# A change to a kernel

A Trainium2 kernel in raw Bass. Each change is traced through the code before it is run; then its result is given, and at the end why.

## The inputs

From the reference program:

~~~python
D_MODEL = 1024
BATCH = 1
SEQ = 512
DEPTH = 2
N_MEM = 256
HEAD_DIM = 64
MIX_WIDTH = 3 * D_MODEL // 4
MIX_HEADS = MIX_WIDTH // HEAD_DIM
MEM_HEADS = 4
MEM_WIDTH = MEM_HEADS * HEAD_DIM
NSA_KV_GROUPS = 4
NSA_GROUP_SIZE = MIX_HEADS // NSA_KV_GROUPS
KV_WIDTH = NSA_KV_GROUPS * HEAD_DIM
CMP_BLOCK = 32
CMP_STRIDE = 16
CMP_HIDDEN = 2 * HEAD_DIM
SEL_BLOCK = 64
SEL_TOPN = 16
WINDOW = 512
NSA_Q_BLOCK = 64
FORCE_SCORE = 1.0e4
NSA_IN = MIX_WIDTH + 6 * KV_WIDTH + 3 * MIX_HEADS + MEM_WIDTH
DECAY_LORA = 64
ICLR_LORA = 64
GATE_LORA = 160
RW_SHIFT = 3 * MIX_WIDTH + DECAY_LORA + ICLR_LORA + GATE_LORA
RW_IN = RW_SHIFT + MEM_WIDTH
GN_EPS = 64e-5
FFN_HIDDEN = -(-8 * D_MODEL // (3 * 256)) * 256
N_NSA = (DEPTH + 1) // 2
N_RWKV = DEPTH // 2
RMS_EPS = 1e-6
NEG_INF = -1e30
DEPTH_2 = 1
MEM_LEN = 256
D_MIX = D_MODEL
SSD_DIM = D_MIX // 2
SSD_HEAD_DIM = 64
SSD_HEADS = SSD_DIM // SSD_HEAD_DIM
SSD_GROUPS = 2
SSD_STATE = 64
CONV_K = 4
CHUNK = 128
SB_HEAD_DIM = 64
def setup_inputs(seed=0):
    out = dict(first_inputs(seed))
    for name, value in second_inputs(seed + 1).items():
        if name != "x":
            out[name + "_2"] = value
    return out
def setup_inputs(seed=0):
    import zlib
    import numpy as np
    out = dict(_drawn_inputs(seed))
    spreads = {}
    factors = {'norm_mem': 7.57,
     'rw_w2': 8.0,
     'rw_k_k': 2.924,
     'rw_lnx_b': 5.107,
     'norm_mix_g_2': 2.809,
     'conv_b_2': 4.397,
     'ssd_norm_g_2': 6.049,
     'sb_norm_g_2': 5.12,
     'norm_xa_g_2': 8.0,
     'norm_mem_g_2': 8.0,
     'norm_ff_g_2': 10.319,
     'final_g_2': 8.081}
    for name, (base, spread) in spreads.items():
        noise = np.random.default_rng([zlib.crc32(name.encode()), seed]).standard_normal(out[name].shape)
        drawn = base * np.exp(spread * noise) if base else spread * noise
        out[name] = __import__('jax').numpy.asarray(drawn.astype(out[name].dtype))
    for name, factor in factors.items():
        out[name] = (out[name] * factor).astype(out[name].dtype)
    return out
~~~

## The kernel

This version passes the check below. Parts that the changes do not touch are left out, as marked.

~~~python
import math
from contextlib import ExitStack
import numpy as np
import concourse.bass as bass
from concourse import mybir
F32 = mybir.dt.float32
F16 = mybir.dt.float16
BF16 = mybir.dt.bfloat16
ALU = mybir.AluOpType
ACT = mybir.ActivationFunctionType
AX = mybir.AxisListType
P = 128
D = 1024
KC = D // P
# ... lines 15 to 43 left out
AHEAD = 2
# ... lines 45 to 49 left out
NBANK = 4
# ... lines 51 to 66 left out
        self.n, self.bank, self.eng, self.order = n, n % NBANK, eng, order
        self.split = None
def block_stack(nc, a, out, upto=None):
    ctx = ExitStack()
    with ctx:
        def sb(name, shape, dt=F32):
# ... lines 73 to 116 left out
        bank = [banks[:, i, :] for i in range(8)]
# ... lines 118 to 127 left out
        acc_full = sem("acc_full")
        evac_v = sem("evac_v")
        evac_a = sem("evac_a")
        consts = sem("consts")
# ... lines 132 to 153 left out
        cmp_pt = sem("cmp_pt")
        cmp_ptv = sem("cmp_ptv")
# ... lines 156 to 167 left out
        qk_lo = sem("qk_lo")
# ... lines 169 to 183 left out
        att_scores = sem("att_scores")
        att_max = sem("att_max")
        att_exp = sem("att_exp")
# ... lines 187 to 190 left out
        att_turned = sem("att_turned")
        att_copied = sem("att_copied")
        att_pv = sem("att_pv")
        att_out = sem("att_out")
# ... lines 195 to 287 left out
        for nm in ("norm1", "norm_mem", "norm2"):
            vrow(nm, a[nm].rearrange("l (k p) -> (l k) p", p=P), 2 * KC)
        for nm in ("final_norm", "final_g_2"):
            vrow(nm, a[nm].rearrange("(k p) -> k p", p=P), KC)
        for nm in ("norm_mix_g_2", "norm_xa_g_2", "norm_mem_g_2", "norm_ff_g_2"):
            vrow(nm, a[nm].rearrange("l (k p) -> (l k) p", p=P), KC)
        for nm in ("ssd_norm_g_2", "sb_norm_g_2"):
            vrow(nm, a[nm].rearrange("l (k p) -> (l k) p", p=P), 4)
        vrow("rw_mu", a["rw_mu"][:, 0:20 * P].rearrange("l (k p) -> (l k) p", p=P), 20)
        for nm in ("rw_w0", "rw_a0", "rw_k_k", "rw_k_a", "rw_lnx_w", "rw_lnx_b"):
# ... lines 298 to 366 left out
        nsa_jobs, cmp_jobs = [], []
# ... lines 368 to 412 left out
        nsa_q, nsa_rest = nsa_jobs, []
# ... lines 414 to 426 left out
        nsa_jobs = nsa_q + nsa_rest
        cmp_bank = lambda i, e: bank[4 + 2 * e + i // 2][:, i % 2 * 6 * NCMP:i % 2 * 6 * NCMP + 6 * NCMP]
        cmp_turns = [range(0, 4), range(4, 8), range(8, H1)]
# ... lines 430 to 439 left out
        groups = []
        att_stage = {}
        nout = [0]
# ... lines 443 to 459 left out
        for c in range(6):
            ob = bank[6 + c % 2]
            heads = [6 * (c // 3) + c % 3, 6 * (c // 3) + 3 + c % 3]
            for i in QORDER:
                for kind, (kT_, v_) in enumerate(((ksT, vs), (kwT, vw))):
                    N = (i + 1) * P
                    dd = dist[:, (TT - 1 - i) * P:S]
                    g0 = (1 + kind) * H1 + heads[0]
                    group((20, 22, 24, 6), (40, 42, 48), N=N, gates=[gates[:, i, g0 + 3 * w:g0 + 3 * w + 1] for w in range(2)],
                          first=([(ob[s_, :], vcb[:, h // R1, :], PTc[0:NCMP, h, :]) for h, s_ in zip(heads, sides)]
                                 if i == QORDER[0] and kind == 0 else None),
                          units=[dict(q=[x[s_, c, i * P:i * P + P] for x in qT], k=[x[s_, c // 3, 0:N] for x in kT_], D=dd,
                                      o=ob[s_, i * P:i * P + P], start=False, slope=slopes[h],
# ... lines 473 to 476 left out
        def mem_groups(l, qm, pb, ptb, out_banks):
            for c in range(2):
                ob = out_banks[c]
                for i in range(TT):
                    group(pb, ptb, N=M, gates=None, first=None, ob=(i == 0), copy_v=False,
                          units=[dict(slope=1.0, q=qm[hf * HD:hf * HD + HD, c, i * P:i * P + P], k=kmT[l][hf * HD:hf * HD + HD, c, :],
                                      D=zeros[:, :], o=ob[hf * HD:hf * HD + HD, i * P:i * P + P], start=True,
                                      v=[vm[l][:, t, (2 * c + hf) * HD:(2 * c + hf + 1) * HD] for t in range(2)])
                                 for hf in range(2)],
# ... lines 486 to 491 stand in the diff
            for c0 in range(0, D, per_panel):
                w = columns(w_dram, c0, per_panel, k)
                for c in range(per_panel // P):
                    t, mm, v = feature_tile(w, c * P, P, h, "v", k=k)
                    jobs.append((t, mm, (c0 // P) + c, v))
            return jobs
        def residual_half(w_dram, h, k, hf):
            ts = [tile("v") for _ in range(4)]
# ... lines 500 to 505 left out
        wo_jobs = [None, []]
        wo_jobs[0] = []
# ... lines 508 to 521 left out
        def swiglu(l):
            nm = deferred(xT, hF, ("norm2", l * KC), [acc_a], rows=rsb[:, :])
# ... lines 524 to 612 left out
        wo_jobs[1], wo_early = [], []
        of_mix = lambda p_, k: mix[p_][:, k, :] if k < JP else hT[p_][:, k, :]
        for c0 in range(0, D, M):
            w = columns(a["w_o"][1], c0, M)
            for c in range(M // P):
# ... lines 618 to 620 left out
                prods = lambda ks: [(w[a_][:, k, c * P:c * P + P], of_mix(b_, k), w, k) for k in ks
# ... lines 622 to 702 left out
        n2b = deferred(xT, hF, ("norm_xa_g_2", 0), [acc_a], eps_col=1, rows=rsb[:, :])
        qx = blk(0, 4)
        xq_jobs = []
        for b in range(2):
            w = columns(a["w_xq_2"][0], b * M, M)
            for c in range(2):
                t, mm, v = feature_tile(w, c * P, P, hF, "v")
                xq_jobs.append((t, mm, qx[:, 2 * b + c, :], v, P ** -0.5))
        att_stage["xa"] = [len(groups)]
        for h in range(XH):
            ob = bank[6 + h % 2]
            for i2 in range(2):
                group((8, 10, 12, 20), (14, 16, 18), N=M, gates=None, first=None, ob=(i2 == 0), copy_v=False,
                      units=[dict(slope=1.0, q=qx[:, h, i * P:i * P + P], k=kxT[:, h, :], D=zeros[:, :], o=ob[:, i * P:i * P + P],
                                  start=True, v=[vx[:, t, h * P:h * P + P] for t in range(2)])
# ... lines 718 to 723 stand in the diff
        for b in range(16):
            w = columns(a["w_ff1_2"][0], b * M, M)
            for c in range(2):
                t, mm, v = feature_tile(w, c * P, P, hF, "v")
# ... lines 728 to 731 left out
        out_sb = blk(0, 4, D)
        out_tiles = [(tile("va"[i // TT]), i % TT, i // TT) for i in range(2 * TT)]
        for (t, _, _), b in zip(out_tiles[TT:], (4, 6, 7, out_tiles[0][0].bank)):
# ... lines 735 to 744 left out
        def read_out(eng, ts):
            for e, s_ in (("v", evac_v), ("a", evac_a)):
                n = [t.order for t in ts if t.eng == e]
                if n:
                    eng.wait_ge(s_, max(n) + 1)
        def done(t):
            return evac_v if t.eng == "v" else evac_a
        def splits_until(m, now):
            while m >= len(splits):
                m -= 1
            while m > now and splits[m]["n"] - NSLOT > splits[now]["n"]:
                m -= 1
            return m
# ... lines 758 to 771 left out
        jobs_of = lambda jobs: [j[0] for j in jobs]
        block = ctx.enter_context(nc.Block())
        @block.sync
        def _(sp):
# ... lines 776 to 790 left out
        def _(pool):
# ... lines 792 to 815 left out
            pool.nop().then_inc(consts, 1)
            def sums(dn, kn=None):
# ... lines 818 to 856 left out
            pool.nop().then_inc(consts, 1)
            def attention(name):
                for g in groups[att_stage[name][0]:att_stage[name][1]]:
                    p_ = g["P"][1][:, 0:g["N"]]
                    pool.wait_ge(att_share, g["n"] + 1)
                    if g["gates"] is None:
                        nc.gpsimd.tensor_scalar(p_, p_, g["st"][:, 3, 1:2], None, ALU.mult).then_inc(att_weight_p, 1)
                    else:
                        nc.gpsimd.tensor_scalar(p_, p_, g["st"][:, 3, 1:2], g["gates"][1], ALU.mult, ALU.mult).then_inc(att_weight_p, 1)
            attention("nsa")
            pool.wait_ge(att_max, att_stage["nsa"][1])
# ... lines 868 to 870 left out
            pool.nop().then_inc(consts, 1)
# ... lines 872 to 874 left out
            for c in range(2):
                pool.wait_ge(att_hi, mem1[4 * c + 3]["out0"] + 1)
                nc.gpsimd.tensor_tensor(h_lo[:, 6 + c, :], qm1[:, c, :], h_hi[:, 6 + c, :], ALU.subtract).then_inc(att_out, 1)
# ... lines 878 to 895 left out
            pool.nop().then_inc(consts, 1)
# ... lines 897 to 928 left out
            sums(nsb)
            sums(n2b)
            attention("xa")
            sums(n2c)
            sums(n2f, KC - 1)
        @block.tensor
        def _(pe):
            mm = nc.tensor.matmul
            seen = set()
            def opened(t):
                if t.n >= NBANK:
                    read_out(pe, [tiles[t.n - NBANK]])
            def arrived(w):
                if w["n"] not in seen:
                    seen.add(w["n"])
                    if "m" in w:
# ... lines 945 to 953 stand in the diff
                        if nm is not None and (nm["j"], p[3]) not in seen:
                            seen.add((nm["j"], p[3]))
                            if p[3] < nm["k"]:
                                pe.wait_ge(nm["sem"], nm["c"] + p[3] + 1)
                        last = mm(v, p[0], p[1], start=(i == 0), stop=(i == len(prods) - 1))
                last.then_inc(acc_full, 1)
            def turned(t, views):
                opened(t)
                for v, src in views:
                    last = nc.tensor.transpose(v, src, ident[0:src.shape[0], 0:src.shape[0]])
                last.then_inc(acc_full, 1)
# ... lines 965 to 974 left out
            def gemm(jobs, nm=None, sums=None, at=0, then={}):
                for n, j in enumerate(jobs):
                    products(j[0], j[1], nm)
                    if n == at and sums is not None:
                        row_sums(sums)
                    if n in then:
                        then[n]()
            def split_sum(halves, h0):
                for hf, ts, ps, h in halves:
                    if hf == 1 and halves is ffn[1][2]:
                        gemm(mem2_jobs, mem2_norm, mem2_norm)
                    for t in ts:
                        opened(t)
                    for w, k0, kk in ps:
                        arrived(w)
                        if hf == 0:
                            pe.wait_ge(hid_lo, h0 + k0 + kk)
                        for c, t in enumerate(ts):
# ... lines 993 to 996 left out
                            if w is ps[-1][0]:
                                last.then_inc(acc_full, 1)
                        if w is not ps[-1][0]:
                            last.then_inc(panel_read, 1)
            def scored(units):
                if not isinstance(units[0][1], list):
                    for o, q, k in units:
                        last = mm(o, q, k, start=True, stop=True)
                    return last
                for i, (a_, b_) in enumerate(((0, 0), (0, 1), (1, 0))):
# ... lines 1007 to 1020 stand in the diff
                    pe.wait_ge(att_weight_p, n + 1)
                    if n:
                        pe.wait_ge(att_copied, n)
                        if groups[n - 1]["copy_v"]:
                            pe.wait_ge(att_copied_v, groups[n - 1]["copies_v"])
                    for w in range(2):
                        for t in range(g["N"] // P):
                            last = nc.tensor.transpose(bank[4 + w][:, t * P:t * P + P], g["P"][w][:, t * P:t * P + P], ident[:])
                    last.then_inc(att_turned, 1)
                def values(g):
# ... lines 1031 to 1034 left out
                    if g["ob"] and g["out0"] >= 2:
                        pe.wait_ge(att_out, g["out0"] - 1)
                    more = dict(skip_group_check=True)
# ... lines 1038 to 1040 left out
                    nt = g["N"] // P
                    turns = [(w, t) for w in range(2) for t in range(nt)]
                    if g["units"][0]["o"].shape[0] == HD:
                        turns.sort(key=lambda wt: wt[1])
                    for w, t in turns:
                        u = g["units"][w]
                        last = mm(u["o"], u["v"][t], g["PT"][w][:, t * P:t * P + P], start=(u["start"] and t == 0),
# ... lines 1048 to 1059 stand in the diff
            for k, t in enumerate(x_tiles):
                if k == KC // 2:
                    pe.wait_ge(vec_in, 16 * len(vec_dmas))
                    vb = bank[vec_tile.bank]
# ... lines 1064 to 1066 left out
            pe.wait_ge(consts, 1)
            gemm(nsa_q, n1a, n1a, NBANK - 1)
            gemm(cmp_jobs)
            arrived(mem_panel)
# ... lines 1071 to 1074 left out
            for j in range(2):
                w, t = cmp_panels[j], cmp_hid[j]
                opened(t)
                arrived(w)
# ... lines 1079 to 1082 left out
                last.then_inc(acc_full, 1)
            gemm(mem_jobs[0], mem_norm[0], mem_norm[0])
            gemm(mem_jobs[1], mem_norm[1])
            for j in range(2):
# ... lines 1087 to 1098 left out
                last.then_inc(acc_full, 1)
            pe.wait_ge(d_root, mem_norm[0]["r"] + 1)
            def cmp_scores():
                pe.wait_ge(kcb_split, 1)
                pe.wait_ge(qk_lo, 6)
                for i in range(TT):
                    for x in range(6):
                        last = scored([(cmp_bank(i, e)[:, x * NCMP:x * NCMP + NCMP],
# ... lines 1107 to 1109 left out
            def cmp_turned(xs):
                pe.wait_ge(cmp_w, 1)
                for x in xs:
                    if x >= 4:
                        pe.wait_ge((cmp_pt, cmp_ptv)[x % 2], (x - 4) // 2 + 1)
                    for i in range(TT):
# ... lines 1116 to 1133 stand in the diff
                    products(g_[0], g_[1], nm)
                    if j == 0:
                        row_sums(nm)
                    products(u_[0], u_[1])
                if f is ffn[1]:
                    arrived(mem2_panel)
# ... lines 1140 to 1149 left out
            def lora(j):
# ... lines 1151 to 1155 left out
                products(t["w"], [(b_("w"), [(lw[0:64, s_], lo[0:64, :], None)])])
                products(t["a"], [(b_("a"), [(lw[64:128, s_], lo[64:128, :], None)])])
                products(t["g"], [(b_("g"), [(lw[:, MIX + j * P:MIX + j * P + P], lo2, None),
                                             (lw2[:, j * P:j * P + P], lo3[0:32, :], None)])])
            def mem_scores(g):
# ... lines 1161 to 1163 left out
                pe.wait_ge(att_exp, n)
                scored([(g["s"][w], u["q"], u["k"]) for w, u in enumerate(g["units"])]).then_inc(att_scores, 1)
            def mem_turn(g):
# ... lines 1167 to 1172 left out
                        last = nc.tensor.transpose(bank[6][:, w * M + t * P:w * M + t * P + P], g["P"][w][:, t * P:t * P + P], ident[:])
                last.then_inc(att_turned, 1)
            def mem_values(g):
# ... lines 1176 to 1179 left out
                for t in range(2):
                    for w, u in enumerate(g["units"]):
                        last = mm(u["o"], u["v"][t], g["PT"][w][:, t * P:t * P + P], start=(t == 0), stop=(t == 1),
                                  skip_group_check=True)
# ... lines 1184 to 1312 left out
            pe.wait_ge(att_out, groups[att_stage["mem1"][1] - 1]["out0"] + 1)
# ... lines 1314 to 1319 left out
            for t, sums_, _, v in wo_jobs[1][0:EARLY]:
                for i, p in enumerate(sums_[0][1]):
                    last = mm(v, p[0], p[1], start=False, stop=(i == 3 * JP - 1), skip_group_check=True)
                last.then_inc(acc_full, 1)
# ... lines 1324 to 1328 left out
            def ssd_tokens():
# ... lines 1330 to 1336 left out
                mm(bank[ac_tile.bank][:, 32:64], ones[:], small[:, 1, :], start=True, stop=True).then_inc(acc_full, 1)
                for g, t in enumerate(gram_tiles):
# ... lines 1339 to 1342 left out
                    last.then_inc(acc_full, 1)
# ... lines 1344 to 1346 left out
            pe.wait_ge(consts, 4)
# ... lines 1348 to 1355 left out
            def ssd_out(c):
# ... lines 1357 to 1365 left out
                for h in (0, 5, 2, 7, 4, 1, 6, 3) if c else ():
                    gs = slice(h // 4 * HD, h // 4 * HD + HD)
                    last = mm(yo(h), SST[gs, h % 4, :], CT[c % 2][gs, (h % 4) * P:(h % 4) * P + P], start=False, stop=True,
                              skip_group_check=True)
# ... lines 1370 to 1425 left out
            pe.wait_ge(ssd_root, 1)
            pe.wait_ge(sf_y, TT)
            n3 = [j[0].bank for j in wout_jobs[0]].index(3)
            if n3 == 0:
# ... lines 1430 to 1440 stand in the diff
                pe.wait_ge(d_hi, n2f["c"] + 4 * kh + 4)
                for k in range(4):
                    last = nc.tensor.transpose(bank[t.bank][:, k * P:k * P + P], yT[:, kh * 4 + k, tt * P:tt * P + P], ident[:])
                last.then_inc(acc_full, 1)
            for t, tt, kh in out_tiles[0:TT]:
                opened(t)
# ... lines 1447 to 1450 left out
            read_out(pe, [out_tiles[0][0]])
            turned_out(*out_tiles[-1])
        @block.scalar
        def _(act):
# ... lines 1455 to 1457 left out
            def split_to(m):
                while at[0] <= m:
                    w = splits[at[0]]
                    act.wait_ge(landed[w["slot"]], w["level"])
                    if at[0] >= NSPLIT:
                        act.wait_ge(*splits[at[0] - NSPLIT]["read"])
                    A(w_hi[:, at[0] % NSPLIT, 0:w["size"]], wring[:, w["slot"], 0:w["size"]], ACT.Copy).then_inc(split_hi, 1)
                    at[0] += 1
            def tile_in(t):
                if t.split is not None:
                    split_to(splits_until(t.split + AHEAD, t.split))
                act.wait_ge(acc_full, t.n + 1)
            def copy_out(t, dst, v, scale=1.0):
                tile_in(t)
                A(dst, v, ACT.Copy if isinstance(scale, float) else ACT.Identity, scale=scale).then_inc(evac_a, 1)
            nsquare = [0]
            def high(dn, k):
                if k == 0 and dn is n1a:
                    read_out(act, [vec_tile])
                A(dn["dst"][0][:, k, 0:dn["n"]], dn["src"][:, k, 0:dn["n"]], ACT.Identity, scale=dgain(dn, k)).then_inc(d_hi, 1)
            def square(dn, k):
                for i, acc in enumerate(dn["accs"]):
# ... lines 1480 to 1486 left out
                    A(to, dn["src"][:, k, 0:dn["n"]], ACT.Square,
                      scale=col(dn["gains"][0], k) if i else 1.0).then_inc(d_sq, 1)
# ... lines 1489 to 1510 left out
            def added(jobs):
                def ready(k):
                    t = jobs[k][0]
                    split_to(splits_until(t.split + AHEAD, t.split))
                    act.wait_ge(evac_v, t.order + 1)
                return ready
            def added_split(halves):
                def ready(k):
                    if k % 4 == 0:
                        for w, _, _ in halves[k // 4][2]:
                            split_to(splits_until(w["m"] + AHEAD, w["m"]))
                    act.wait_ge(evac_v, halves[k // 4][1][k % 4].order + 1)
                return ready
            def by_token(t, dst, v, tts, c0=0):
                tile_in(t)
                for i, tt in enumerate(tts):
                    last = A(dst[:, i, :], v[:, i, :], ACT.Identity, scale=rcol[:, c0 + tt:c0 + tt + 1])
                last.then_inc(evac_a, 1)
            def plain(jobs, then={}, n0=0):
                nlist = n0
                for i, (t, _, dst, v, sc) in enumerate(jobs):
                    split_to(splits_until(t.split + AHEAD, t.split))
                    if isinstance(dst, list):
                        act.wait_ge(evac_v, t.order + 1)
                        A(dst[0], tzs[:, nlist % 2, :], ACT.Copy if isinstance(sc, float) else ACT.Identity, scale=sc).then_inc(qk_hi, 1)
                        nlist += 1
                    elif t.eng == "a":
# ... lines 1538 to 1554 stand in the diff
                    if n >= 3:
                        act.wait_ge(att_pv, n - 2)
                    for w in range(1 if g["copy_v"] else 2):
                        last = A(g["PT"][w][:, 0:g["N"]], bank[4 + w][:, 0:g["N"]], ACT.Copy)
                    last.then_inc(att_copied, 1)
                def output(g):
                    if g["evac"] is not None:
# ... lines 1562 to 1568 stand in the diff
                    if i - TO_VALUES >= g0:
                        output(groups[i - TO_VALUES])
            def exp_ln():
                nc.scalar.preload_act_table_set("natural_log_exp_and_others")
# ... lines 1573 to 1578 left out
            def scaled(k):
                read_out(act, [x_tiles[k]])
# ... lines 1581 to 1607 left out
            prepare(mem_norm[0], lambda k: read_out(act, [mem_tiles[k // 2]]))
            prepare(mem_norm[1], lambda k: None)
            split_to(mem_jobs[0][0][0].split)
            for j in range(2):
                act.wait_ge(gelu_in, j + 1)
                A(ctmp[:], ctmp[:], ACT.Exp, scale=-2.0 * math.sqrt(2.0 / math.pi)).then_inc(gelu_exp, 1)
            m = mem_jobs[0][0][0].split
            split_to(splits_until(m + AHEAD, m))
            root(mem_norm[0]).then_inc(d_root, 1)
            plain(mem_jobs[0] + mem_jobs[1])
            act.wait_ge(d_root, 1)
            def gates_exp():
                act.wait_ge(gate_exp_in, 1)
                A(gates[:], gates[:], ACT.Exp, scale=-1.0).then_inc(gate_exp, 1)
            def cmp_exp():
                act.wait_ge(cmp_u, 1)
                A(CU[:], CU[:], ACT.Exp).then_inc(cmp_e, 1)
            def cmp_copies(xs):
                for x in xs[0::2]:
                    act.wait_ge(cmp_t, x + 1)
                    A(PTc[0:NCMP, cmp_head(x), :], bank[4 + x % 4][0:NCMP, :], ACT.Copy).then_inc(cmp_pt, 1)
            m = gate_job[0].split
# ... lines 1630 to 1641 stand in the diff
                A(hid[0][:, j, :], hraw[1][:, j % 2, :], ACT.Copy).then_inc(hid_hi, 1)
            def swiglu_act(f, jw):
                nm, jobs, halves, h0, then = f
                prepare(nm, added(jw))
                root(nm).then_inc(d_root, 1)
                for g_, u_, j in jobs:
                    t = g_[0]
                    split_to(splits_until(t.split + AHEAD, t.split))
# ... lines 1650 to 1655 left out
                if f is ffn[1]:
# ... lines 1657 to 1659 left out
                    prepare(mem2_norm, lambda k: read_out(act, [mem2_tiles[k // 2]]))
                ready = added_split(halves)
                for k in range(KC):
                    if k == 4 and f is ffn[1]:
                        m = mem2_jobs[0][0].split
# ... lines 1665 to 1699 left out
            def lora(j):
                t, to = rp_tiles[j], (bonT[:, j, :], bT[:, j, :])
                for i, (n, c0) in enumerate((("w", 0), ("a", 6))):
                    tile_in(t[n])
                    A(to[i], bank[t[n].bank][:], ACT.Exp, scale=-1.0, bias=ncols[:, c0 + j:c0 + j + 1]).then_inc(evac_a, 1)
# ... lines 1705 to 1712 left out
            def mem_copy(g):
                n = g["n"]
                act.wait_ge(att_turned, n + 1)
# ... lines 1716 to 1718 left out
            def mem_probs(g):
                n = g["n"]
                if n - mem1[0]["n"] >= 3:
                    act.wait_ge(att_turned, n - 2)
                act.wait_ge(att_max, n + 1)
                for w in range(2):
                    last = A(g["P"][w], g["s"][w], ACT.Exp, scale=-1.0,
                             bias=g["st"][:, 0, w:w + 1], accum_out=g["st"][:, 2, w:w + 1])
                last.then_inc(att_exp, 1)
            def rp_squares(j):
# ... lines 1729 to 1731 left out
                A(tmp[j][1], kT7[:, j, :], ACT.Square, scale=col("rw_k_k", j)).then_inc(rp_square, 1)
            def rp_factors(j):
# ... lines 1734 to 1736 left out
                A(t2_, t2_, ACT.Exp, scale=-0.5).then_inc(rp_root, 1)
# ... lines 1738 to 1740 left out
                A(t3_, bonT[:, j, :], ACT.Exp, scale=S0).then_inc(rp_exp, 1)
# ... lines 1742 to 1758 left out
            for i, (t, _, dst, v, j, m) in enumerate(rw_jobs):
                split_to(splits_until(t.split + AHEAD, t.split))
                if j is not None:
                    act.wait_ge(evac_v, t.order + 1)
                    A(dst, tzr[0:m, n % 2, :], ACT.Identity, scale=omu[0:m, j:j + 1]).then_inc(shifted, 1)
# ... lines 1764 to 1770 left out
            act.wait_ge(att_out, mem1[-1]["out0"] + 1)
# ... lines 1772 to 1774 left out
            def gn_logs(d):
                act.wait_ge(gn_sum, d + 1)
                A(chunk(bT, d), jn(bank[7][:, 0:384]), ACT.Ln, scale=1.0 / HD, bias=eps[:, 2:3]).then_inc(gn_log, 1)
            def gn_roots(d):
                act.wait_ge(gn_log, d + 1)
                A(chunk(bT, d), chunk(bT, d), ACT.Exp, scale=-0.5).then_inc(gn_root, 1)
# ... lines 1781 to 1783 left out
            for c in range(NCH + 1):
# ... lines 1785 to 1799 left out
                for l in range(1, 6):
# ... lines 1801 to 1804 left out
                    if c == 0:
                        for j in ((0,), (1,), (2,), (3,), (4, 5))[l - 1]:
                            act.wait_ge(gn_shift, j + 1)
                            A(gT[:, j, :], gT[:, j, :], ACT.Copy, scale=col("rw_lnx_w", j)).then_inc(gn_gain, 1)
# ... lines 1809 to 1827 left out
            A(rcol[:, 4:8], rcol[:, 4:8], ACT.Exp, scale=-0.5).then_inc(nf_root, 1)
# ... lines 1829 to 1834 left out
            for n, (t, _, dst, v, c) in enumerate(conv_jobs):
                split_to(splits_until(t.split + AHEAD, t.split))
                act.wait_ge(evac_v, t.order + 1)
                A(dst, tz2[:, n % 2, :], ACT.Identity, scale=col("conv_w_2", 18 + c), bias=col("conv_b_2", c)).then_inc(conv_a, 1)
# ... lines 1839 to 1843 left out
            def ssd_steps():
# ... lines 1845 to 1847 left out
                A(small[:, 2, :], small[:, 2, :], ACT.Ln, bias=eps[:, 3:4]).then_inc(sd_a, 1)
# ... lines 1849 to 1851 left out
            def ssd_decays():
                act.wait_ge(sd_v, 2)
                A(small[:, 3:5, :], small[:, 3:5, :], ACT.Exp).then_inc(sd_a, 1)
            plain(qkv_jobs, {0: ssd_steps, 3: ssd_tokens, 4: ssd_decays})
            def soft(u):
                act.wait_ge(sb_min, u + 1)
                A(SPv(u), SPv(u), ACT.Exp).then_inc(sb_exp, 1)
                act.wait_ge(sb_exp, u + 1)
                A(SPv(u), SPv(u), ACT.Ln, bias=eps[:, 3:4]).then_inc(sb_ln, 1)
            def ssd_er(H):
# ... lines 1862 to 1864 left out
                A(ER[H % 2], bank[0], ACT.Exp).then_inc(sc_er, 1)
# ... lines 1866 to 1876 left out
            for u in range(4 * NP):
# ... lines 1878 to 1887 left out
                if u == 13:
                    act.wait_ge(ssd_sum, 1)
                    link(A(rsb[:, :], bank[0], ACT.Ln, scale=1.0 / SD, bias=eps[:, 1:2]))
                    A(rsb[:, :], rsb[:, :], ACT.Exp, scale=-0.5).then_inc(ssd_root, 1)
# ... lines 1892 to 1900 left out
                if u == 15:
                    for k in range(4):
                        act.wait_ge(ssd_scaled, k + 1)
                        A(h_hi[:, k, :], zT[:, k, :], ACT.Identity, scale=col("ssd_norm_g_2", k)).then_inc(ssd_cast, 1)
# ... lines 1905 to 1907 left out
                A(WTv(u), Zv(u), ACT.Exp).then_inc(sb_weight, 1)
# ... lines 1909 to 1913 left out
            square(nsb, 3)
            for t, _, _, _ in wout_jobs[0]:
                split_to(splits_until(t.split + AHEAD, t.split))
            root(nsb).then_inc(d_root, 1)
# ... lines 1918 to 1925 stand in the diff
            for n, (t, _, j, v) in enumerate(ff1_jobs):
                split_to(splits_until(t.split + AHEAD, t.split))
                hidden(2 * FT + n)
            prepare(n2f, added_split(ff2_halves))
            root(n2f).then_inc(d_root, 1)
            act.wait_ge(d_root, n2f["r"] + 1)
            for t, tt, kh in out_tiles:
                if t.eng == "a":
                    tile_in(t)
                    A(out_sb[:, tt, kh * 512:kh * 512 + 512], bank[t.bank][:], ACT.Identity,
                      scale=rcol[:, tt:tt + 1]).then_inc(evac_a, 1)
        @block.vector
        def _(dve):
# ... lines 1939 to 1941 left out
            def split_to(m):
                while at[0] <= m:
                    w = splits[at[0]]
                    sl = at[0] % NSPLIT
                    dve.wait_ge(split_hi, at[0] + 1)
                    V.tensor_tensor(w_lo[:, sl, 0:w["size"]], wring[:, w["slot"], 0:w["size"]], w_hi[:, sl, 0:w["size"]],
                                    ALU.subtract).then_inc(split_lo, 1)
                    at[0] += 1
            def tile_in(t):
                if t.split is not None:
                    split_to(splits_until(t.split + AHEAD, t.split))
                dve.wait_ge(acc_full, t.n + 1)
            def copy_out(t, dst, v, scale=1.0):
# ... lines 1955 to 1957 left out
                else:
                    V.tensor_scalar(dst, v, scale, None, ALU.mult).then_inc(evac_v, 1)
# ... lines 1960 to 1969 left out
            def plain(jobs, rows=rsb[:, :], c0=0, then={}, n0=0):
                back = None
                for i, (t, _, dst, v, sc) in enumerate(jobs):
                    split_to(splits_until(t.split + AHEAD, t.split))
                    if isinstance(dst, list):
                        n = n0 if back is None else back[0] + 1
                        if n >= 2:
                            dve.wait_ge(qk_lo, n - 1)
                        tile_in(t)
                        V.scalar_tensor_tensor(tzs[:, n % 2, :], v, 1.0 / HS, rows, ALU.mult, ALU.mult).then_inc(evac_v, 1)
                        if back is not None:
                            qk_rest(*back)
                        back = (n, dst, sc)
                    elif t.eng == "v":
                        tile_in(t)
                        if isinstance(sc, range):
                            by_token(t, dst, v, sc, c0)
                        else:
                            V.scalar_tensor_tensor(dst, v, (sc or 1.0) / HS, rows, ALU.mult, ALU.mult).then_inc(evac_v, 1)
                    if back is not None and not isinstance(dst, list):
                        qk_rest(*back)
                        back = None
                    if i in then:
                        then[i]()
                if back is not None:
                    qk_rest(*back)
            def qk_rest(n, dst, sc):
                dve.wait_ge(qk_hi, n + 1)
                V.scalar_tensor_tensor(dst[1], tzs[:, n % 2, :], sc, dst[0], ALU.mult, ALU.subtract).then_inc(qk_lo, 1)
            def add_residual(jobs, dn):
                for t, _, k, v in jobs:
# ... lines 2001 to 2005 left out
            def add_half(half, dn, scale=1.0):
                hf, ts, ps, h = half
                for w, _, _ in ps:
                    split_to(splits_until(w["m"] + AHEAD, w["m"]))
                for c, t in enumerate(ts):
                    tile_in(t)
                    x_ = xT[:, 4 * hf + c, :]
                    V.scalar_tensor_tensor(x_, bank[t.bank][:], scale, x_, ALU.mult, ALU.add).then_inc(evac_v, 1)
                    if c and dn is not None:
                        low(dn, 4 * hf + c - 1)
                if dn is not None:
                    low(dn, 4 * hf + 3)
            def hidden(n):
# ... lines 2019 to 2034 stand in the diff
                    if g["n"] >= 3:
                        dve.wait_ge(att_weight_p, g["n"] - 2)
                    V.reciprocal(st[:, 3, :], st[:, 2, :]).then_inc(att_share, 1)
                    dve.wait_ge(att_share, g["n"] + 1)
                    p_ = g["P"][0][:, 0:g["N"]]
                    if g["gates"] is None:
                        V.tensor_scalar(p_, p_, st[:, 3, 0:1], None, ALU.mult).then_inc(att_weight, 1)
                    else:
                        V.tensor_scalar(p_, p_, st[:, 3, 0:1], g["gates"][0], ALU.mult, ALU.mult).then_inc(att_weight, 1)
                def copy(g):
                    if g["copy_v"]:
                        dve.wait_ge(att_turned, g["n"] + 1)
                        if g["n"] >= 3:
                            dve.wait_ge(att_pv, g["n"] - 2)
                        V.tensor_copy(g["PT"][1][:, 0:g["N"]], bank[5][:, 0:g["N"]]).then_inc(att_copied_v, 1)
                def output(g):
                    if g["evac"] is not None:
                        dve.wait_ge(att_hi, g["out0"] + 1)
# ... lines 2053 to 2059 stand in the diff
                    if g0 <= i - TO_TURN < g1:
                        copy(groups[i - TO_TURN])
                    if i - TO_VALUES >= g0:
                        output(groups[i - TO_VALUES])
# ... lines 2064 to 2078 left out
            split_to(splits_until(AHEAD, 0))
# ... lines 2080 to 2090 left out
            def placed(n):
                t, _, dst, v, c = cmp_jobs[n]
# ... lines 2093 to 2145 left out
            def gates_in():
                t, _, v = gate_job
# ... lines 2148 to 2151 left out
            def cmp_peaks():
# ... lines 2153 to 2155 left out
                dve.wait_ge(consts, 2)
# ... lines 2157 to 2180 left out
            def cmp_copies(xs):
                for x in xs[1::2]:
                    dve.wait_ge(cmp_t, x + 1)
                    V.tensor_copy(PTc[0:NCMP, cmp_head(x), :], bank[4 + x % 4][0:NCMP, :]).then_inc(cmp_ptv, 1)
            gates_in()
            plain(nsa_rest, then={1: cmp_peaks, 2: cmp_shifted, 4: cmp_weights,
                                  6: lambda: cmp_copies(cmp_turns[0]), 7: lambda: cmp_copies(cmp_turns[1]),
# ... lines 2188 to 2195 stand in the diff
                nm, jobs, halves, h0, then = f
                for g_, u_, j in jobs:
                    tile_in(g_[0])
                    if j == 0:
                        dve.wait_ge(d_root, nm["r"] + 1)
# ... lines 2201 to 2217 left out
                add_half(halves[0], then)
# ... lines 2219 to 2230 left out
            def mix_shifted(n):
                _, _, dst, _, j, m = shift_jobs[n]
# ... lines 2233 to 2235 left out
            def mem_shape(g):
                dve.wait_ge(att_scores, g["n"] + 1)
# ... lines 2238 to 2240 left out
                last.then_inc(att_max, 1)
            def mem_weigh(g):
                st = g["st"]
                dve.wait_ge(att_exp, g["n"] + 1)
                dve.wait_ge(att_weight_p, g["n"] - 2)
                V.reciprocal(st[:, 3, :], st[:, 2, :]).then_inc(att_share, 1)
                dve.wait_ge(att_share, g["n"] + 1)
                V.tensor_scalar(g["P"][0], g["P"][0], st[:, 3, 0:1], None, ALU.mult).then_inc(att_weight, 1)
# ... lines 2249 to 2305 left out
            for i, (t, _, dst, v, j, m) in enumerate(rw_jobs):
                tile_in(t)
                if i == 0:
                    dve.wait_ge(d_root, n1b["r"] + 1)
                    dve.wait_ge(consts, 3)
# ... lines 2311 to 2459 left out
            t, _, v = dt_job
# ... lines 2461 to 2492 left out
            dve.wait_ge(consts, 4)
# ... lines 2494 to 2566 left out
            for t, _, k, v in wout_jobs[0]:
# ... lines 2568 to 2570 left out
            for n, (t, _, k, v) in enumerate(wout_jobs[1]):
# ... lines 2572 to 2575 left out
                V.tensor_tensor(xT[:, k, :], xT[:, k, :], tzo[:, n % 2, :], ALU.add).then_inc(evac_v, 1)
                if k:
                    low(n2b, k - 1)
            low(n2b, KC - 1)
# ... lines 2580 to 2589 stand in the diff
                if n == 0:
                    dve.wait_ge(d_root, n2c["r"] + 1)
                if j >= 2:
                    dve.wait_ge(hid_lo, 2 * FT + j - 1)
# ... lines 2594 to 2626 left out
~~~

## The check

Each version is built for the chip and then run in the instruction-level simulator with its race detector on. The run must end, and the outputs must be finite and agree with the reference within bounds. A version can fail by a data race, a semaphore race, a deadlock, NaN or inf, wrong values, a read of memory that it has not written, or a refusal by the build. The simulator fills memory that was never written with NaN and refuses most reads of bytes that still belong to an earlier tile.

## Change 1, to the kernel above

~~~diff
--- before.py
+++ after.py
@@ -486,6 +486,11 @@
                           evac=(ob, 6 + c) if i == TT - 1 else None)
         mem_groups(0, qmT, (20, 22, 24, 6), (40, 42, 48), bank[6:8])
         att_stage["nsa"].append(len(groups))
+        AHEAD_SCORES = 2
+        def first_banks(name):
+            for i in range(AHEAD_SCORES):
+                groups[att_stage[name][0] + i]["s"] = [bank[4 + 2 * i + w] for w in range(2)]
+        first_banks("nsa")
         def residual(w_dram, h, k):
             jobs = []
             per_panel = PANEL // k
@@ -718,6 +723,7 @@
                              for i in (2 * i2, 2 * i2 + 1)],
                       evac=(ob, h) if i2 == 1 else None)
         att_stage["xa"].append(len(groups))
+        first_banks("xa")
         wxo_jobs = residual(a["w_xo_2"][0], hT, 4)
         n2c = deferred(xT, hF, ("norm_ff_g_2", 0), [acc_a], eps_col=1, rows=rsb[:, :])
         ff1_jobs = []
@@ -945,9 +951,11 @@
                         pe.wait_ge(split_lo, w["m"] + 1)
                     else:
                         pe.wait_ge(landed[w["slot"]], w["level"])
-            def products(t, sums, nm=None):
+            def products(t, sums, nm=None, between=None):
                 opened(t)
-                for v, prods in sums:
+                for x, (v, prods) in enumerate(sums):
+                    if x and between is not None:
+                        between()
                     for i, p in enumerate(prods):
                         if p[2] is not None:
                             arrived(p[2])
@@ -1007,14 +1015,28 @@
                     for o, q, k in units:
                         last = mm(o, q[a_], k[b_], start=(i == 0), stop=(i == 2))
                 return last
-            def attention(name):
+            def scores(g):
+                n = g["n"]
+                if n >= 2:
+                    pe.wait_ge(att_exp, n - 1)
+                last = scored([(g["s"][w][:, 0:g["N"]], u["q"], u["k"]) for w, u in enumerate(g["units"])])
+                last.then_inc(att_scores, 1)
+            def begun(job, name, np_, outs):
+                t, sums_, _, v = job
+                pe.wait_ge(att_exp, max(g["n"] for g in groups[0:att_stage[name][1]] if g["n"] % 2 == t.bank // 2) + 1)
+                pe.wait_ge(att_out, outs)
+                opened(t)
+                for i, p in enumerate(sums_[0][1][0:np_]):
+                    arrived(p[2])
+                    mm(v, p[0], p[1], start=(i == 0), stop=False, skip_group_check=True)
+            def finished(job, np_):
+                t, sums_, _, v = job
+                rest = sums_[0][1][np_:]
+                for i, p in enumerate(rest):
+                    last = mm(v, p[0], p[1], start=False, stop=(i == len(rest) - 1), skip_group_check=True)
+                last.then_inc(acc_full, 1)
+            def attention(name, at=0, drain=[]):
                 g0, g1 = att_stage[name]
-                def scores(g):
-                    n = g["n"]
-                    if n >= 2:
-                        pe.wait_ge(att_exp, n - 1)
-                    last = scored([(g["s"][w][:, 0:g["N"]], u["q"], u["k"]) for w, u in enumerate(g["units"])])
-                    last.then_inc(att_scores, 1)
                 def turn(g):
                     n = g["n"]
                     pe.wait_ge(att_weight, n + 1)
@@ -1048,12 +1070,14 @@
                                   stop=(t == nt - 1), **more)
                     last.then_inc(att_pv, 1)
                 for i in range(g0, g1 + TO_VALUES):
-                    if i < g1:
+                    if g0 + at <= i < g1:
                         scores(groups[i])
                     if i - TO_VALUES >= g0:
                         values(groups[i - TO_VALUES])
                     if g0 <= i - TO_TURN < g1:
                         turn(groups[i - TO_TURN])
+                    if 0 <= i - g1 < len(drain):
+                        drain[i - g1]()
             pe.wait_ge(ident_ready, 1)
             arrived(x_panels[0])
             arrived(x_panels[1])
@@ -1116,18 +1140,25 @@
                         last = nc.tensor.transpose(bank[4 + x % 4][0:NCMP, i * P:i * P + P], CU[:, i * H1 + x, :], ident[:])
                     last.then_inc(cmp_t, 1)
             gemm([gate_job])
-            gemm(nsa_rest, then={1: cmp_scores, 6: lambda: cmp_turned(cmp_turns[0]),
+            def first_scores():
+                read_out(pe, jobs_of(nsa_jobs[0:-1]))
+                pe.wait_ge(qk_lo, sum(isinstance(j[2], list) for j in nsa_jobs))
+                pe.wait_ge(consts, 2)
+                pe.wait_ge(cmp_pt, 6)
+                pe.wait_ge(cmp_ptv, 6)
+                for g in groups[0:AHEAD_SCORES]:
+                    scores(g)
+            gemm(nsa_rest[0:-1], then={1: cmp_scores, 6: lambda: cmp_turned(cmp_turns[0]),
                                  7: lambda: cmp_turned(cmp_turns[1]), 8: lambda: cmp_turned(cmp_turns[2])})
+            products(nsa_rest[-1][0], nsa_rest[-1][1], None, first_scores)
             if upto == "nsa":
                 return
             read_out(pe, jobs_of(nsa_jobs))
-            pe.wait_ge(qk_lo, sum(isinstance(j[2], list) for j in nsa_jobs))
-            pe.wait_ge(consts, 2)
-            pe.wait_ge(cmp_pt, 6)
-            pe.wait_ge(cmp_ptv, 6)
-            attention("nsa")
+            attention("nsa", AHEAD_SCORES, [lambda n=n: begun(wo_jobs[0][n], "nsa", 18, 6) for n in range(NBANK)])
             pe.wait_ge(att_out, groups[att_stage["nsa"][1] - 1]["out0"] + 1)
-            gemm(wo_jobs[0])
+            for j in wo_jobs[0][0:NBANK]:
+                finished(j, 18)
+            gemm(wo_jobs[0][NBANK:])
             def swiglu_pe(f):
                 nm, jobs, halves, h0, then = f
                 for g_, u_, j in jobs:
@@ -1430,11 +1461,17 @@
                 pe.wait_ge(sb_out, NP)
             gemm(wout_jobs[0], nssd, then={n3 - 1: lambda: pe.wait_ge(sb_out, NP)})
             gemm(wout_jobs[1], nsb, nsb)
-            gemm(xq_jobs, n2b, n2b)
+            def xa_scores():
+                read_out(pe, jobs_of(xq_jobs[0:1]))
+                for g in groups[att_stage["xa"][0]:att_stage["xa"][0] + AHEAD_SCORES]:
+                    scores(g)
+            gemm(xq_jobs, n2b, n2b, then={2: xa_scores})
             read_out(pe, jobs_of(xq_jobs))
-            attention("xa")
+            attention("xa", AHEAD_SCORES, [lambda n=n: begun(wxo_jobs[n], "xa", 9, nout[0] - 1) for n in range(NBANK)])
             pe.wait_ge(att_out, nout[0])
-            gemm(wxo_jobs)
+            for j in wxo_jobs[0:NBANK]:
+                finished(j, 9)
+            gemm(wxo_jobs[NBANK:])
             gemm(ff1_jobs, n2c, n2c)
             split_sum(ff2_halves, 2 * FT)
             def turned_out(t, tt, kh):
@@ -1538,17 +1575,17 @@
                         by_token(t, dst, v, sc)
                     if i in then:
                         then[i]()
-            def attention(name):
+            def probs(g):
+                n = g["n"]
+                if n >= 4:
+                    act.wait_ge(att_turned, n - 3)
+                act.wait_ge(att_max, n + 1)
+                for w in range(2):
+                    last = A(g["P"][w][:, 0:g["N"]], g["s"][w][:, 0:g["N"]], ACT.Exp, scale=-1.0,
+                             bias=g["st"][:, 0, w:w + 1], accum_out=g["st"][:, 2, w:w + 1])
+                last.then_inc(att_exp, 1)
+            def attention(name, at=0):
                 g0, g1 = att_stage[name]
-                def probs(g):
-                    n = g["n"]
-                    if n >= 4:
-                        act.wait_ge(att_turned, n - 3)
-                    act.wait_ge(att_max, n + 1)
-                    for w in range(2):
-                        last = A(g["P"][w][:, 0:g["N"]], g["s"][w][:, 0:g["N"]], ACT.Exp, scale=-1.0,
-                                 bias=g["st"][:, 0, w:w + 1], accum_out=g["st"][:, 2, w:w + 1])
-                    last.then_inc(att_exp, 1)
                 def copy(g):
                     n = g["n"]
                     act.wait_ge(att_turned, n + 1)
@@ -1562,7 +1599,7 @@
                         act.wait_ge(att_pv, g["n"] + 1)
                         A(h_hi[:, g["evac"][1], :], g["evac"][0][:], ACT.Copy).then_inc(att_hi, 1)
                 for i in range(g0, g1 + TO_VALUES):
-                    if i < g1:
+                    if g0 + at <= i < g1:
                         probs(groups[i])
                     if g0 <= i - TO_TURN < g1:
                         copy(groups[i - TO_TURN])
@@ -1630,12 +1667,10 @@
             split_to(splits_until(m + AHEAD, m))
             plain(nsa_rest, {0: gates_exp, 3: cmp_exp,
                              6: lambda: cmp_copies(cmp_turns[0]), 7: lambda: cmp_copies(cmp_turns[1]),
-                             8: lambda: cmp_copies(cmp_turns[2])}, len(nsa_q))
+                             8: lambda: (cmp_copies(cmp_turns[2]), [probs(g) for g in groups[0:AHEAD_SCORES]])}, len(nsa_q))
             if upto == "nsa":
                 return
-            m = wo_jobs[0][0][0].split
-            split_to(splits_until(m + AHEAD, m))
-            attention("nsa")
+            attention("nsa", AHEAD_SCORES)
             def hidden(n):
                 j = n % FT if n < 2 * FT else n - 2 * FT
                 act.wait_ge(hid_f32, n + 1)
@@ -1918,8 +1953,6 @@
             prepare(n2b, added(wout_jobs[1]))
             root(n2b).then_inc(d_root, 1)
             plain(xq_jobs)
-            m = wxo_jobs[0][0].split
-            split_to(splits_until(m + AHEAD, m))
             attention("xa")
             prepare(n2c, added(wxo_jobs))
             root(n2c).then_inc(d_root, 1)
@@ -2019,16 +2052,16 @@
                 j = n % FT if n < 2 * FT else n - 2 * FT
                 dve.wait_ge(hid_hi, n + 1)
                 V.tensor_tensor(hid[1][:, j, :], hraw[1][:, j % 2, :], hid[0][:, j, :], ALU.subtract).then_inc(hid_lo, 1)
-            def attention(name):
+            def shape(g):
+                n = g["n"]
+                N = g["N"]
+                dve.wait_ge(att_scores, n + 1)
+                for w, u in enumerate(g["units"]):
+                    last = V.tensor_tensor_reduce(g["s"][w][:, 0:N], g["s"][w][:, 0:N], u["D"], -u["slope"], 3.0e38,
+                                                  ALU.add, ALU.min, g["st"][:, 0, w:w + 1])
+                last.then_inc(att_max, 1)
+            def attention(name, at=0):
                 g0, g1 = att_stage[name]
-                def shape(g):
-                    n = g["n"]
-                    N = g["N"]
-                    dve.wait_ge(att_scores, n + 1)
-                    for w, u in enumerate(g["units"]):
-                        last = V.tensor_tensor_reduce(g["s"][w][:, 0:N], g["s"][w][:, 0:N], u["D"], -u["slope"], 3.0e38,
-                                                      ALU.add, ALU.min, g["st"][:, 0, w:w + 1])
-                    last.then_inc(att_max, 1)
                 def weigh(g):
                     st = g["st"]
                     dve.wait_ge(att_exp, g["n"] + 1)
@@ -2053,7 +2086,7 @@
                         b_, c = g["evac"]
                         V.tensor_tensor(h_lo[:, c, :], b_[:], h_hi[:, c, :], ALU.subtract).then_inc(att_out, 1)
                 for i in range(g0, g1 + TO_VALUES):
-                    if i < g1:
+                    if g0 + at <= i < g1:
                         shape(groups[i])
                     if g0 <= i - 1 < g1:
                         weigh(groups[i - 1])
@@ -2188,8 +2221,6 @@
                                   8: lambda: cmp_copies(cmp_turns[2])}, n0=len(nsa_q))
             if upto == "nsa":
                 return
-            m = wo_jobs[0][0][0].split
-            split_to(splits_until(m + AHEAD, m))
             attention("nsa")
             add_residual(wo_jobs[0], ffn[0][0])
             def swiglu_dve(f):
@@ -2580,10 +2611,8 @@
             m = xq_jobs[0][0].split
             split_to(splits_until(m + AHEAD, m))
             dve.wait_ge(d_root, n2b["r"] + 1)
-            plain(xq_jobs)
-            m = wxo_jobs[0][0].split
-            split_to(splits_until(m + AHEAD, m))
-            attention("xa")
+            plain(xq_jobs, then={2: lambda: [shape(g) for g in groups[att_stage["xa"][0]:att_stage["xa"][0] + AHEAD_SCORES]]})
+            attention("xa", AHEAD_SCORES)
             add_residual(wxo_jobs, n2c)
             for n, (t, _, j, v) in enumerate(ff1_jobs):
                 tile_in(t)
~~~

### Trace

1. Hunks in order.
   - `first_banks` moves the scores of the first two groups of "nsa" and "xa" to banks 4,5 and 6,7.
   - `products` gains `between`.
   - On PE, `scores` moves out of `attention`; `begun` and `finished` split an output job; `attention` gains `at` and a `drain` list.
   - The PE nsa call hoists two scores into the last `nsa_rest` job, with four drains (18 products, `att_out` 6) and four `finished`.
   - The PE xa call hoists two scores after `xq_jobs[2]`, with four drains (9 products, `att_out` `nout[0] - 1`).
   - On ACT, `probs` moves out and the first two nsa ones run at job 8. Two split blocks go.
   - On DVE, `shape` moves out and the first two xa ones run at job 2. Two split blocks go.

2. How often does `between` run? Once for each sum after the first. A V projection by token has width 256, and a bank holds 512 fp32, so such a job has two sums and one call. The job list is left out. Two-sum by-token use is consistent with `by_token(t, dst, v, tts)`, but the last job cannot be confirmed.

3. Is a cmp turn lost by `nsa_rest[0:-1]`? `then` key 8 needs at least ten jobs. The visible widths suggest two query-memory, two plus two key and two plus two value jobs, which is ten, with index 9 last. The construction is left out, so nothing is charged here.

4. Can ACT block at job 8? It waits `att_max` 1, while DVE shapes group 0 only after job 9. PE issues the scores inside job 9 after `read_out(... nsa_jobs[0:-1])`, `qk_lo`, `cmp_pt` 6 and `cmp_ptv` 6, all of which come from jobs up to 8. DVE at job 9 could need a `split_hi` from ACT's job 9 only if jobs 8 and 9 use different panels. Two halves of one V projection share a panel. The deciding lines are left out, so this stays unproved.

5. Are banks 4 to 7 free for the nsa scores? `cmp_pt` 6 and `cmp_ptv` 6 say that all twelve copies out of `bank[4 + x % 4]` are complete. `turn(0)` overwrites banks 4,5 only after `att_weight` 1, which follows `att_exp` 1. Bank 6 is first written by `values(0)`, which follows the copy of group 0. ACT issues that copy after both exps, and the Trainium skill (PSUM page) states that the ScalarE queue is strict FIFO. That bank reuse holds.

6. The xa lead: `read_out(pe, jobs_of(xq_jobs[0:1]))` covers `qx[:, 0, ...]`, which both groups of head 0 read. DVE shapes them at the same job 2, before its job 3. ACT continues through `plain(xq_jobs)` without waiting for them, then runs both probs. No cycle arises there.

7. The removed split blocks: job `t.split + AHEAD` already splits two panels beyond the last job. The xa output has k=4, so its panel carries more columns. For wo, 256-column panels would put the first four jobs in two panels. Lookahead of 2 reaches both if they follow directly. `splits` order is left out; nothing printed contradicts this.

8. Is an output bank reused too early by `begun`? Banks 0,1 were scored by even groups and banks 2,3 by odd ones. `g["n"] % 2 == t.bank // 2` takes the last matching group and waits its exp. ACT's read is then over, and DVE's came before it through `att_max`. For these banks the test closes.

9. Do the drains all run, and are their waits reachable? The PE loop is `for i in range(g0, g1 + TO_VALUES)`. Within a trip the order is scores, `values(groups[i - TO_VALUES])`, turn, then `drain[i - g1]`. Four drains need i = g1 to g1+3, so `TO_VALUES >= 4`.
   - With `TO_VALUES` 3 or less, `drain[3]` never runs. `finished` for job 3 then adds only its last products with `start=False`. Per the Trainium skill's PSUM page, a matmul without the clearing flag adds where the written bit is set, so job 3 would hold old scores plus a partial sum.

10. With `TO_VALUES` 4, run the loops. For nsa, 6*4*2 = 48 groups plus 8 mem groups give 56. Drain 0 at i = 56 wants `att_out` 6, whose last group is index 47, with values issued at i = 51. That is reachable.
    - For xa, four heads with two groups each give relative indices 0 to 7. `evac` sits on indices 1, 3, 5 and 7. `nout[0] - 1` therefore means that head 2, index 5, has been written out.
    - Trip i = 8 issues values(4), a possible turn, then `drain[0]`, which runs `pe.wait_ge(att_out, outs)`. values(5) is issued only at i = 9, behind that wait on the same queue.
    - ACT's `output` of head 2 waits `att_pv` of index 5, and DVE's `output` waits `att_hi`. So `att_out` stops at `nout[0] - 2`: PE waits for DVE, DVE for ACT, ACT for PE.

11. Could another count avoid both results? Having values(5) before the drain at i = 8 needs `TO_VALUES <= 3`; running all four drains needs at least 4. No value serves both. Its definition is left out, so ring depths are the printed hint: `probs` waits `att_turned, n - 3` (four P slots) and `copy` waits `att_pv, n - 2` (three PT slots). These fit a turn distance near 3 and a values distance of 4 or 5, which leads to step 10. They do not prove it.

12. Ranking: the drain conflict yields a failure for every value of `TO_VALUES`. At 4 or more the xa stage hangs after a sound nsa drain; at 3 or less the fourth output tile is wrong. The ring depths make the larger distance likelier, so the forecast is a deadlock at the first xa drain, with wrong values as the alternative.

Verdict before the run: it deadlocks (chance of passing: 6 in 100).

### Result

The version deadlocked.

~~~text
DeadlockException: Deadlock detected!
simulate(): machine quiescent with 17 timeline(s) still parked — deadlock:
  core 0 I-1233: parked on SemWait { wait: SyncWait { sync_type: semaphore, id: 137, ant_name: Some("d_sq"), wait_mode: sem_ge_imm, wait_value: Some(78), wait_reg: None }, receive_overhead_ns: 8 }
  core 0 I-13165: parked on SemWait { wait: SyncWait { sync_type: semaphore, id: 170, ant_name: Some("att_out"), wait_mode: sem_ge_imm, wait_value: Some(13), wait_reg: None }, receive_overhead_ns: 12 }
  core 0 I-17259: parked on SemWait { wait: SyncWait { sync_type: semaphore, id: 167, ant_name: Some("att_turned"), wait_mode: sem_ge_imm, wait_value: Some(71), wait_reg: None }, receive_overhead_ns: 4 }
  core 0 I-20686: parked on SemWait { wait: SyncWait { sync_type: semaphore, id: 132, ant_name: Some("att_hi"), wait_mode: sem_ge_imm, wait_value: Some(13), wait_reg: None }, receive_overhead_ns: 7 }
[cut]
~~~

## Trying a fix

Step 10 found it: `att_out` 13 is `nout[0] - 1`. DVE's `att_hi` 13 shows `att_out` already reached 12, while ACT's `att_turned` 71 waits for PE's next turn. Only two heads may precede the drains: six products. The nsa drain was passed.

~~~diff
--- before.py
+++ after.py
@@ -1468,8 +1468,8 @@
             gemm(xq_jobs, n2b, n2b, then={2: xa_scores})
             read_out(pe, jobs_of(xq_jobs))
-            attention("xa", AHEAD_SCORES, [lambda n=n: begun(wxo_jobs[n], "xa", 9, nout[0] - 1) for n in range(NBANK)])
+            attention("xa", AHEAD_SCORES, [lambda n=n: begun(wxo_jobs[n], "xa", 6, nout[0] - 2) for n in range(NBANK)])
             pe.wait_ge(att_out, nout[0])
             for j in wxo_jobs[0:NBANK]:
-                finished(j, 9)
+                finished(j, 6)
             gemm(wxo_jobs[NBANK:])
             gemm(ff1_jobs, n2c, n2c)
~~~

DVE had moved past head 1 while PE was parked, so a wait for `nout[0] - 2` is satisfied and the remaining values and turns can issue. Six products read heads 0 and 1 only if each head's three products stand together, which is likely from the nsa split. `finished` starts at the same index, so none is lost or repeated. The removed split blocks and the later output jobs remain unproved beyond the old stop. Chance of passing: 85 in 100.

The patched version passed the check.

The run bears out that `att_out` 12 is reachable at the first drain; it was not run on a chip. The patch cures the fault and keeps the early starts. It gives up the early start of head 2's three products. "Only two heads may precede the drains" holds for the first drain; later ones might await head 2, depending on the left-out `TO_VALUES`. The products' order, guessed from left-out lines, was not tested alone.

## Why change 1 failed

The rule comes from the code: a wait cannot be met by work issued later on the same in-order queue. Before the change, `pe.wait_ge(att_out, nout[0])` stood after the whole `attention` loop, so PE had issued every turn and value before it waited for the last outputs. A chip would hang too, since the waits are part of the program.

The trace in hindsight. Step 10 decided it, with step 11 closing the escape. Step 10 closed the cycle through ACT's output of head 2. The message shows ACT parked before that output in its queue, at copy(70), which also waits for work that PE issues behind the drain.

The stop settles a turn distance of 3: turn(69) was issued by PE trip 72 and turn(70) was not. The values distance is 4 or 5. Below 4 the awaited values would precede the first drain, and above 5 values(67) would not yet be issued and `att_out` could not have reached 12. So the loss of the fourth drain in step 9 does not occur.

Steps 2, 3, 4 and 7 rested on left-out job lists or panel orders. The failing run got past the nsa stage, and the patched version passes with those parts unchanged.

To carry over. When early work with a wait is inserted into the tail of a software-pipelined queue, count which group's values and turns have already been issued in that trip, and check that the awaited count needs no group issued later on the same queue.
